# A change to a kernel

A Trainium2 kernel in raw Bass. Each change is traced through the code before it is run; then its result is given, and at the end why.

## The inputs

From the reference program:

~~~python
D_MODEL = 1024
BATCH = 1
SEQ = 256
DEPTH = 2
SC_WIDTH = D_MODEL // 2
SC_KERNEL = 3
MLA_HEADS = 8
MLA_NOPE = 64
MLA_ROPE = 32
MLA_V = 64
MLA_Q_RANK = 384
MLA_KV_RANK = 256
ROPE_BASE = 10000.0
Q_BLOCK = 128
IN_COLS = 3 * SC_WIDTH + MLA_Q_RANK + MLA_KV_RANK + MLA_ROPE
MIX_WIDTH = SC_WIDTH + MLA_HEADS * MLA_V
CONF_KERNEL = 31
CONF_WIDTH = D_MODEL
D_FF = 4 * D_MODEL
N_EVEN = (DEPTH + 1) // 2
N_ODD = DEPTH // 2
EPS = 1e-6
DEPTH_2 = 1
HEAD_DIM = 64
ROPE_THETA = 10000.0
NORM_EPS = 1e-6
NEG_INF = -1e30
DIFF_HEADS = 4
DIFF_V_DIM = 2 * HEAD_DIM
DIFF_WIDTH = DIFF_HEADS * DIFF_V_DIM
NSA_HEADS = 8
NSA_KV_GROUPS = 2
NSA_HEADS_PER_GROUP = NSA_HEADS // NSA_KV_GROUPS
NSA_WIDTH = NSA_HEADS * HEAD_DIM
KV_COLS = NSA_KV_GROUPS * HEAD_DIM
CMP_BLOCK = 32
CMP_STRIDE = 16
CMP_HIDDEN = 4 * HEAD_DIM
SLC_BLOCK = 64
SLC_TOPK = 16
WINDOW = 512
NSA_Q_BLOCK = 64
N_BRANCHES = 3
MIX_WIDTH_2 = DIFF_WIDTH + NSA_WIDTH
_drawn_inputs = setup_inputs
def setup_inputs(seed=0):
    out = dict(first_inputs(seed))
    for name, value in second_inputs(seed + 1).items():
        if name != "x":
            out[name + "_2"] = value
    return out
def setup_inputs(seed=0):
    import zlib
    import numpy as np
    out = dict(_drawn_inputs(seed))
    spreads = {}
    factors = {'even_q_norm': 8.0,
     'even_kv_norm': 7.534,
     'odd_b_pw1': 3.904,
     'odd_ln_b': 4.138,
     'lambda_q1_2': 200.0,
     'lambda_q2_2': 8.0,
     'lambda_k2_2': 8.0,
     'diff_subln_2': 3.244,
     'k_cmp_pos_2': 64.0,
     'v_cmp_pos_2': 4.585,
     'ffn_post_norm_2': 3.014,
     'lambda_k1_2': 8.0,
     'k_cmp_w1_2': 5.223,
     'k_cmp_w2_2': 5.025}
    for name, (base, spread) in spreads.items():
        noise = np.random.default_rng([zlib.crc32(name.encode()), seed]).standard_normal(out[name].shape)
        drawn = base * np.exp(spread * noise) if base else spread * noise
        out[name] = jnp.asarray(drawn.astype(out[name].dtype))
    for name, factor in factors.items():
        out[name] = (out[name] * factor).astype(out[name].dtype)
    return out
~~~

## The kernel

This version passes the check below. Parts that the changes do not touch are left out, as marked.

~~~python
from contextlib import ExitStack
import numpy as np
import concourse.bass as bass
from concourse import mybir
F32 = mybir.dt.float32
F32R = mybir.dt.float32r
BF16 = mybir.dt.bfloat16
I32 = mybir.dt.int32
ALU = mybir.AluOpType
ACT = mybir.ActivationFunctionType
AX = mybir.AxisListType.X
ds = bass.ds
P = 128
T = 256
M = T // P
D = 1024
KD = D // P
# ... lines 18 to 27 left out
FFT = 128
BLOCKS = 3
SPANS = ((0, 85), (171, 256), (85, 171))
MIDDLE = 2
assert all(b - a <= FFT - TAPS + 1 for a, b in SPANS)
HD = 64
# ... lines 34 to 52 left out
def shape_constants():
# ... lines 54 to 57 left out
    inv = (1.0 / (np.float32(10000.0) ** (np.arange(0, HD, 2, dtype=np.float32) / np.float32(HD)))).astype(np.float32)
# ... lines 59 to 73 left out
    half = np.arange(1, FFT // 2)
# ... lines 75 to 83 left out
    both = np.arange(FFT) < FFT - 2
    for i, (first, end) in enumerate(SPANS):
        at = tokens[i] - (first - CONV_PAD)
        inside = (at >= 0) & (at < FFT)
        c[:, C_FWD + i * P:C_FWD + (i + 1) * P] = np.where(inside[:, None], wave(is_sin, at), 0.0)
        at = tokens[i] - first
# ... lines 90 to 104 left out
FIRST = {}
_n = 0
for _name, _count in STAGES:
    FIRST[_name] = _n
# ... lines 109 to 114 left out
        self.eng, self.sem, self.count, self.turn, self.per = eng, sem, 0, None, 0
# ... lines 116 to 120 left out
        self.turn, self.per, self.at = turn, per, self.count
# ... lines 122 to 124 left out
        self.turn = None
def two_blocks(nc, a, out):
    with ExitStack() as ctx:
# ... lines 128 to 130 left out
        def S(name):
            if name not in sems:
                sems[name] = ctx.enter_context(nc.semaphore(name))
            return sems[name]
# ... lines 135 to 138 left out
        act_hl = sb("act_hl", [P, KD, 2 * T], F32R)
        hl2 = sb("hl2", [P, 5, 2 * T], F32R)
        nrm = sb("nrm", [P, M, D])
# ... lines 142 to 149 left out
        def AR(at, *dims, p=P, p0=0):
            n = int(np.prod(dims))
            v = arena[p0:p0 + p, at:at + n]
            if len(dims) == 2:
                return v.rearrange("p (a b) -> p a b", a=dims[0])
            if len(dims) == 3:
                return v.rearrange("p (a b c) -> p a b c", a=dims[0], b=dims[1])
            if len(dims) == 4:
                return v.rearrange("p (a b c d) -> p a b c d", a=dims[0], b=dims[1], c=dims[2])
            return v
# ... lines 160 to 166 left out
        qT, kT1 = nrm[:, :, :].rearrange("p m (h t) -> p (m h) t", h=4), AR(2048, NH, T)
        lat = AR(4104, M, QR + KVR)
        prob = [AR(at, M, T) for at in (4104, 4616, 1536)]
        probT = [AR(5128 + 512 * i, M, T) for i in range(4)]
        qf, kf = AR(6152, M, NH, QKD), AR(7688, M, NH, QKD)
        v1 = AR(9224, M, NH, VD)
# ... lines 173 to 179 stand in the diff
        taps_w = [AR(4864, D, p=TAPS, p0=p0) for p0 in (0, 64)]
        rawb = AR(5888, 2048)
        sel_raw = AR(7936, 2, P)
        pq = AR(8192, 2, D)
        eg = AR(10240, 2, T)
        bias_pw1 = hl2[:, 0:2, :].rearrange("p a n -> p (a n)")
        bias_rest = hl2[:, 2:4, :].rearrange("p a n -> p (a n)")
# ... lines 187 to 193 stand in the diff
        nqT_swap = gain[3][:, :].rearrange("p (a t) -> p a t", a=4)
        p2 = [AR(768 * i, 2, 384) for i in range(2)]
        pt2 = [AR(at, 2, 384) for at in (1536, 2304, 4096, 7168)]
# ... lines 197 to 203 left out
        t1, t2 = nrm[:, 0, :], nrm[:, 1, :]
# ... lines 205 to 207 left out
        vsel = nrm[:, 1, 0:512].rearrange("p (h d) -> p h d", h=8)
        pcT = nrm[:, 1, 512:768]
# ... lines 210 to 237 left out
        gain_col = st[:, 176:176 + KD]
# ... lines 239 to 242 left out
        rstd = st[:, 2:4]
        mhalf = st[:, 4:12]
        ss4, rs4 = st[:, 12:16], st[:, 16:20]
        mv = st[:, 20:24].rearrange("p (m c) -> p m c", m=2)
        bns = st[:, 24:48].rearrange("p (m h c) -> p m h c", m=2, h=2)
        ss8, rs8 = st[:, 48:56], st[:, 56:64]
        nmx = [st[:, 72 + 4 * i:76 + 4 * i] for i in range(2)]
        rsum = [st[:, 80 + 4 * i:84 + 4 * i] for i in range(2)]
# ... lines 251 to 257 stand in the diff
        crs = st[:, 128:144]
        VC = {}
        r = 0
        for name, n in (("ln_g", 8), ("ln_b", 8), ("sc", 12), ("kpos", 16), ("vpos", 16)):
# ... lines 262 to 264 left out
        def vcol(name, i, n=1):
            return col[:, 0, VC[name] + i:VC[name] + i + n]
        ps = ctx.enter_context(nc.psum_tensor("ps", [P, 8, 512], F32))
        ACC, UP = 0, 4
        TURN_BANK = (ACC, ACC, ACC, ACC, UP, ACC)
# ... lines 270 to 272 left out
        SPEC = 6
        FILTER = (SPEC, ACC)
        def tall_out(bank, m, width=1024):
            return ps[:, bank + 2 * m:bank + 2 * m + 2, :].rearrange("p b n -> p (b n)")[:, 0:width]
        def turned(bank, k0, n):
            v = ps[:, bank:bank + 4, :].rearrange("p b (h t) -> p (b h) t", h=2)
# ... lines 279 to 286 stand in the diff
            return turned_tile(bank, m, k0 // 4)[:, k0 % 4:k0 % 4 + n, :]
        FIRST_STEPS = ((0, 0, 2), (0, 2, 2), (1, 0, 4), (0, 4, 4), (1, 4, 2), (1, 6, 2))
        FIRST_TURNS = (0, 1, 3, 2, 4, 5)
# ... lines 290 to 303 left out
        pw2 = view_k(a["odd_w_pw2"][0])
# ... lines 305 to 328 left out
        for c, (n0, n) in enumerate(W2C):
            for j in range(4):
                k0, kn, c0, cn = (4 * (j % 2), 4, n0 + 512 * (1 - j // 2), 512) if c == 2 else (2 * j, 2, n0, n)
# ... lines 332 to 355 left out
        with nc.Block() as block:
# ... lines 357 to 487 left out
            def _(gp):
                me = Steps(gp, S("pool_step"))
                cursor = [0]
                def hi(n):
# ... lines 492 to 495 left out
                    gp.tensor_scalar(w_hi[slot_of(n)][:, 0:w], raw[slot_of(n)][:, 0:w], 1.0, 0.0,
                                     ALU.mult, ALU.add).then_inc(S("w_hi"), 1)
# ... lines 498 to 501 left out
                def hi_in_loop(n, turn, per):
# ... lines 503 to 506 left out
                    gp.tensor_scalar(w_hi[slot_of(n)][:, :], raw[slot_of(n)][:, :], 1.0, 0.0,
                                     ALU.mult, ALU.add).then_inc(S("w_hi"), 1)
# ... lines 509 to 520 left out
                def row_rsqrt(dst, sums, m, eps=EPS):
# ... lines 522 to 525 left out
                    gp.tensor_tensor(dst[:, m:m + 1], h, mhalf[:, 0:1], ALU.pow).then_inc(S("rstd"), 1)
# ... lines 527 to 544 left out
                def boundary(s, last):
# ... lines 546 to 548 left out
                    if s == 4:
                        gp.wait_ge(S("normed"), 16)
# ... lines 551 to 568 left out
                    gp.wait_ge(S("normed"), all_normed - 2)
# ... lines 570 to 578 left out
                    gp.tensor_tensor(rs_pre[:, m:m + 1], h, mhalf[:, 0:1], ALU.pow).then_inc(S("rstd"), 1)
# ... lines 580 to 686 left out
            def _(dve):
                me = Steps(dve, S("dve_step"))
                link = me.link
                tt, stt, tsc = dve.tensor_tensor, dve.scalar_tensor_tensor, dve.tensor_scalar
# ... lines 691 to 714 left out
                def act_lo(src, k0, n, count, scale=1.0):
                    dve.wait_ge(S("act_hi"), count)
                    dst, high = act_hl[:, k0:k0 + n, T:2 * T], act_hl[:, k0:k0 + n, 0:T].bitcast(F32)
                    if scale == 1.0:
                        tt(dst, src, high, ALU.subtract).then_inc(S("act_lo"), 1)
                    else:
                        stt(dst, src, scale, high, ALU.mult, ALU.subtract).then_inc(S("act_lo"), 1)
                norms, rsts, outs, ssqs = [0], [0], [0], [0]
                his = [0]
# ... lines 724 to 726 left out
                half = (slice(0, 512), slice(512, D))
# ... lines 728 to 732 left out
                        dve.wait_ge(S("tile_out"), outs[0] + 1)
# ... lines 734 to 782 left out
                def low_half(m, bank, k0):
                    n = TILE_STEP[m]
                    his[0] += 1
                    dve.wait_ge(S("act_hi"), his[0])
                    k = slice(k0, k0 + n)
                    tt(act_hl[:, k, T + m * P:T + (m + 1) * P], turned_part(bank, m, k0, n),
                       act_hl[:, k, m * P:(m + 1) * P].bitcast(F32), ALU.subtract).then_inc(S("act_lo"), 1)
# ... lines 790 to 864 left out
                def first_low(i):
                    m, k0, n = FIRST_STEPS[i]
                    his[0] += 1
                    dve.wait_ge(S("act_hi"), his[0])
# ... lines 869 to 871 left out
                    ins.then_inc(S("act_lo"), 1)
                dve.wait_ge(S("gain_turned"), 1)
                dve.tensor_copy(gain_col, ps[:, UP + 2, 0:KD]).then_inc(S("gain_col"), 1)
# ... lines 875 to 902 left out
                for i, quarter in enumerate((0.25, 0.0)):
# ... lines 904 to 911 left out
                    tsc(red, red, -3.1415925, None, ALU.max).then_inc(S("angles"), 1)
# ... lines 913 to 943 left out
                for i, (k, n) in enumerate(((0, 2), (2, 2), (4, 1))):
                    dve.wait_ge(S("lat_hi"), i + 1)
                    tt(hl2[:, k:k + n, T:2 * T], turned(ACC, k, n), hl2[:, k:k + n, 0:T].bitcast(F32),
                       ALU.subtract).then_inc(S("lat_lo"), 1)
# ... lines 948 to 996 left out
                tt(gate_b, gate_b, gate_c, ALU.mult).then_inc(S("ya"), 1)
# ... lines 998 to 1025 left out
                def mlp(n0, s):
# ... lines 1027 to 1057 left out
                    hidden_lo(MLP_BLOCKS - 1, act_hl)
# ... lines 1059 to 1061 left out
                def gated(b):
                    for m in range(M):
                        dve.wait_ge(S("gate_tanh"), 2 * b + m + 1)
                        stt(nrm[:, m, T * b:T * b + T], eg[:, m, :], 1.0, ps[:, PW_BANKS[b][m], 0:T], ALU.add, ALU.mult)\
                            .then_inc(S("u"), 1)
                def filtered(b):
                    for i, blks in enumerate((slice(0, 2), slice(2, 3))):
# ... lines 1069 to 1088 stand in the diff
                lo_until(n + 3)
                for b in range(4):
                    gated(b)
                    lo_until(n + 2 * b + 4)
                    filtered(b)
                    if b == 0:
# ... lines 1095 to 1141 stand in the diff
                def tab(c, m, *shape):
                    v = cst[:, c + 64 * m:c + 64 * m + 64]
                    for _ in shape:
# ... lines 1145 to 1149 left out
                for m in range(M):
                    tables = cst[:, C_COS:C_COS + 256].rearrange("p (a m d) -> p a m d", a=2, m=M)[:, :, m]
                    link(tsc(tables, tables, mix_factor[:, m:m + 1], None, ALU.mult))
                piece_done(n + 3)
                kd = tok2.rearrange("p (m a g u d) -> p m a g u d", m=2, a=4, g=2, u=2)
                for m in range(M):
                    src = tall_out(ACC, m, 768).rearrange("p (a v g d) -> p a v g d", a=3, v=2, g=2)[:, :, 0]
# ... lines 1157 to 1162 left out
                tsc(gates[:, :, :], gates[:, :, :], 1.0, 0.5, ALU.add, ALU.mult).then_inc(S("gates"), 1)
# ... lines 1164 to 1224 left out
                def compressed_kv():
                    dve.wait_ge(S("cmp_kv"), 1)
                    tsc(kcT, kc_ps, 0.5, None, ALU.mult).then_inc(S("kcT"), 1)
# ... lines 1228 to 1230 left out
                def compressed_shift():
# ... lines 1232 to 1240 left out
                    tt(pcv, pcv, cmx.unsqueeze(2).to_broadcast([P, 16, 15]), ALU.subtract).then_inc(S("cshift"), 1)
# ... lines 1242 to 1278 left out
                for j in range(2):
                    his[0] += 1
                    dve.wait_ge(S("act_hi"), his[0])
                    stt(act_hl[:, 2 * j:2 * j + 2, T:2 * T], turned(ACC + 2, 2 * j, 2), subln,
                        act_hl[:, 2 * j:2 * j + 2, 0:T].bitcast(F32), ALU.mult, ALU.subtract).then_inc(S("act_lo"), 1)
# ... lines 1284 to 1294 left out
                def silu_gate(i, first=False):
# ... lines 1296 to 1307 left out
                    tt(hb[:, 0:2, :], gsum, usum, ALU.mult).then_inc(S("ff_hidden"), 1)
# ... lines 1309 to 1335 left out
            def _(act):
# ... lines 1337 to 1344 left out
                his = [0]
                def piece_done(n, turn=0, per=0):
                    act.wait_ge(S("pe_piece"), turn * per + n + 1)
                def act_high(src, k0, n, scale=1.0):
                    f(act_hl[:, k0:k0 + n, 0:T], src, ACT.Copy, scale=scale).then_inc(S("act_hi"), 1)
                turns, outs = [0], [0]
                def hi(n):
# ... lines 1352 to 1356 left out
                    f(w_hi[slot_of(n)][:, 0:w], raw[slot_of(n)][:, 0:w], ACT.Copy).then_inc(S("w_hi"), pieces_at(n))
# ... lines 1358 to 1362 left out
                def post_square(m, h, last):
                    if m == 0 and h == 0:
                        outs[0] += 1
                        act.wait_ge(S("tile_out"), outs[0])
                    elif m == 0:
                        act.wait_ge(S("gained"), outs[0])
                    elif h == 0:
                        act.wait_ge(S("half_out"), outs[0])
# ... lines 1371 to 1375 left out
                def high_tile(m, bank):
                    n = TILE_STEP[m]
                    for k0 in range(0, KD, n):
                        turns[0] += 1
                        act.wait_ge(S("turned"), turns[0])
                        f(act_hl[:, k0:k0 + n, m * P:(m + 1) * P], turned_part(bank, m, k0, n), ACT.Copy)\
                            .then_inc(S("act_hi"), 1)
# ... lines 1383 to 1428 left out
                def first_high(i):
# ... lines 1430 to 1433 left out
                    ins.then_inc(S("act_hi"), 1)
                def second_piece_half(j):
# ... lines 1436 to 1438 left out
                    f(w_hi[1][:, c], raw[1][:, c], ACT.Copy).then_inc(S("w_hi" if j else "front_hi"), 1)
# ... lines 1440 to 1472 left out
                for c0, c1, i in ((0, QR, 0), (QR, QR + KVR, 2)):
                    for m in range(M):
                        f(lat[:, m, c0:c1], ps[:, ACC + 2 * m + i // 2, 0:c1 - c0], ACT.Square,
                          scale=1.0 / (c1 - c0) ** 0.5, accum_out=ss4[:, i + m:i + m + 1]).then_inc(S("lat_ssq"), 1)
# ... lines 1477 to 1482 left out
                for i, (k, n) in enumerate(((0, 2), (2, 2), (4, 1))):
                    act.wait_ge(S("lat_turned"), i + 1)
                    f(hl2[:, k:k + n, 0:T], turned(ACC, k, n), ACT.Copy).then_inc(S("lat_hi"), 1)
# ... lines 1486 to 1490 left out
                for m in range(M):
                    src = tall_out(ACC, m, NH * QKD).rearrange("p (h d) -> p h d", h=NH)[:, :, 0:NOPE]
                    f(qf[:, m, :, 0:NOPE], src, ACT.Copy).then_inc(S("q_nope"), 1)
# ... lines 1494 to 1497 left out
                f(kf[:, 0, :, 0:NOPE], kv_0[:, :, 0:NOPE], ACT.Copy).then_inc(S("kv_0"), 1)
                def queries_copied(j):
                    act.wait_ge(S("q_turned"), j + 1)
                    f(qT[0:QKD, 2 * j:2 * j + 2, :], ps[0:QKD, ACC + j, :].rearrange("p (h t) -> p h t", h=2),
                      ACT.Copy, scale=float(QKD) ** -0.5).then_inc(S("qT"), 1)
# ... lines 1503 to 1549 left out
                def mlp(n0, s):
# ... lines 1551 to 1561 left out
                    def hidden_hi(i, turn, dst=hl2, js=range(2)):
                        for j in js:
# ... lines 1564 to 1566 left out
                            f(dst[:, 2 * j:2 * j + 2, 0:T], hb[:, 2 * j:2 * j + 2, :], ACT.Copy).then_inc(S("hid_hi"), 1)
# ... lines 1568 to 1577 left out
                    if s == 0:
# ... lines 1579 to 1581 left out
                        f(bias_pw1, rawb[:, 0:1024], ACT.Copy).then_inc(S("bias_hi"), 1)
                    (boundary if s == 0 else boundary_later)(2 * s + 2, n0 + 4 * MLP_BLOCKS - 1)
                mlp(FIRST["mlp0"], 0)
                def filter_out(j):
                    act.wait_ge(S("pq"), j + 1)
                    f(pq[:, j, :], ps[:, FILTER[j]:FILTER[j] + 2, :].rearrange("p b n -> p (b n)"), ACT.Copy)\
# ... lines 1588 to 1591 left out
                f(bias_rest, rawb[:, 1024:2048], ACT.Copy).then_inc(S("bias_hi"), 1)
                for b in range(4):
                    piece_done(FIRST["pw1"] + 2 * b + 1)
                    for m in range(M):
                        if b:
                            act.wait_ge(S("u"), 2 * b - 1 + m)
                        f(eg[:, m, :], ps[:, PW_BANKS[b][m], T:2 * T], ACT.Tanh, scale=0.5).then_inc(S("gate_tanh"), 1)
# ... lines 1599 to 1635 stand in the diff
                hi(n + 4)
                hi(n + 5)
                hi(n + 6)
                act.wait_ge(S("mix_factor"), 1)
                act.wait_ge(S("roped"), 1)
                for m in range(M):
                    src = tall_out(ACC, m)[:, 0:792]
                    scale = mix_factor[:, m:m + 1]
                    f(vsw[:, m, :, :], src[:, 256:768].rearrange("p (a v n) -> p a v n", a=2, v=2)[:, :, 1, :], ACT.Copy,
                      scale=scale)
                    f(gates[:, m, :], src[:, 768:792], ACT.Tanh, scale=half_factor[:, m:m + 1])
                    kd = tok2.rearrange("p (m a g u d) -> p m a g u d", m=2, a=4, g=2, u=2)
                    for u in range(2):
                        ins = f(kd[:, m, 3, :, u, :], src[:, 128:256].rearrange("p (g d) -> p g d", g=2), ACT.Copy, scale=scale)
# ... lines 1650 to 1662 left out
                for j in range(4):
                    act.wait_ge(S("dqk_turned"), j + 1)
                    f(dqkT[:, 2 * j:2 * j + 2, :], ps[:, UP + j, :].rearrange("p (h t) -> p h t", h=2), ACT.Copy,
                      scale=HD ** -0.5 if j < 2 else 1.0).then_inc(S("dqkT"), 1)
                def hidden_out():
                    piece_done(FIRST["cmp"] + 3)
                    f(hpre, cmp_ps, ACT.Copy).then_inc(S("hpre"), 1)
                def queries_turned(swap):
                    for j in range(2):
                        act.wait_ge(S("nq_turned"), 2 * swap + j + 1)
                        f((nqT, nqT_swap)[swap][:, 2 * j:2 * j + 2, :], ps[:, ACC + 2 + j, :].rearrange("p (h t) -> p h t", h=2), ACT.Copy,
                          scale=HD ** -0.5).then_inc(S("nqT"), 1)
                def diff_out(u):
                    act.wait_ge(S("att_out"), u + 1)
                    scale = [rinv[u % 4][:, 2 * m:2 * m + 1] for m in range(M)]
# ... lines 1678 to 1695 left out
                def probs_turned(u):
# ... lines 1697 to 1701 left out
                    if u < DH:
                        f(pt2[u % 2][:, 0, :], ps[:, UP + 2, 0:384], ACT.Copy).then_inc(S("att_pT"), 1)
                    else:
                        f(pt2[(u - DH) % 4], ps[:, 4:6, 0:384], ACT.Copy).then_inc(S("att_pT"), 1)
# ... lines 1706 to 1712 left out
                for m in range(M):
                    f(dv[:, m, :], ps[:, ACC + m, :], ACT.Copy, scale=mix_factor[:, m:m + 1]).then_inc(S("dv"), 1)
# ... lines 1715 to 1722 left out
                f(hid_th, hid_ps, ACT.Tanh, scale=0.5).then_inc(S("hid_tanh"), 1)
# ... lines 1724 to 1757 left out
                def gate_half(i, turn):
# ... lines 1759 to 1767 left out
                    if turn is None:
                        act.wait_ge(S("spread"), 1)
                        f(factor_row, ps[:, ACC, 0:T], ACT.Copy).then_inc(S("factor_row"), 1)
                    act.wait_ge(S("ff_arg"), i + 1)
                    f(esum, esum, ACT.Tanh, scale=0.5).then_inc(S("ff_tanh"), 1)
                def ff_hi(i, dst=hl2):
                    act.wait_ge(S("ff_hidden"), i + 1)
                    f(dst[:, 0:2, 0:T], hb[:, 0:2, :], ACT.Copy, scale=0.5).then_inc(S("ff_hi"), 1)
# ... lines 1776 to 1790 left out
            def _(pe):
                def mm(o, l, r, start, stop):
                    return pe.matmul(o, l, r, start=start, stop=stop, skip_group_check=True)
                def turn(o, src):
                    return pe.transpose(o, src, ident[0:src.shape[0], 0:src.shape[0]])
                def keep_warm(bank, n):
                    for _ in range(n):
                        mm(ps[:, bank, :], mask_id[:, :], mask_neg[:, :].unsqueeze(1).to_broadcast([P, 4, P]), True, True)
# ... lines 1799 to 1802 left out
                def wide(n, bank, lhs_k0, moving, first, last, k, cols, turn_=0, per=0, read=None, out=None):
# ... lines 1804 to 1806 left out
                    for c0 in range(0, cols // P, 2):
                        if read:
                            pe.wait_ge(S(read[0]), read[1 + c0 // 2])
# ... lines 1810 to 1824 left out
                def tall(n, bank, lhs, lhs_k0, first, last, k, cols, turn_=0, per=0, tiles=range(M), free=True, half=None, apart=2, split=512, low_last=False, k_waits=None):
                    if low_last:
                        pe.wait_ge(S("w_hi"), n + 1)
                    else:
                        arrived(n, turn_, per)
                    wh = w_hi[slot_of(n)][:, 0:k * cols].rearrange("p (k n) -> p k n", k=k)
                    wl = w_lo[slot_of(n)][:, 0:k * cols].rearrange("p (k n) -> p k n", k=k)
                    for parts in ((0, 2), (1,)) if low_last else ((0, 1, 2),):
                        if parts == (1,):
                            arrived(n, turn_, per)
                        for kk in range(k):
                            if k_waits:
                                need_lows(k_waits[kk])
                            for m in tiles:
                                h = lhs[:, lhs_k0 + kk, m * P:(m + 1) * P]
                                l = lhs[:, lhs_k0 + kk, T + m * P:T + (m + 1) * P]
                                for part in parts:
                                    lt, w = ((h, wh), (h, wl), (l, wh))[part]
                                    for j, c0 in enumerate(range(0, cols, split)):
                                        if half is not None and j != half:
                                            continue
                                        c1 = min(cols, c0 + split)
                                        ins = mm(ps[:, bank + apart * m + j, 0:c1 - c0], lt, w[:, kk, c0:c1],
                                                 first and kk == 0 and part == 0, last and kk == k - 1 and part == 2)
                    if free:
                        ins.then_inc(S("pe_piece"), 1)
                    return ins
                def tall_by_tile(n, lhs, first=False, waits=None, turn_bank=None):
                    for j, (src, k0) in enumerate(lhs):
                        if waits and waits[j]:
                            pe.wait_ge(S(waits[j][0]), waits[j][1])
                        ins = tall(n + j, ACC, src, k0, first and j == 0, j == len(lhs) - 1, 2, 1024, tiles=(0,), free=False)
                    ins.then_inc(S("tile_out"), 1)
                    for h in range(2):
                        for j, (src, k0) in enumerate(lhs):
                            if h == 1 and j == len(lhs) - 1 and turn_bank is not None:
                                turn_m(turn_bank, 0)
                            ins = tall(n + j, ACC, src, k0, first and j == 0, j == len(lhs) - 1, 2, 1024, tiles=(1,),
                                       free=h == 1, half=h)
                        if h == 0:
                            ins.then_inc(S("half_out"), 1)
                normed, lows = [0], [0]
                def turn_half(bank, m, j):
                    normed[0] += 1
                    pe.wait_ge(S("normed"), normed[0])
# ... lines 1870 to 1872 left out
                def turn_m(bank, m):
                    for j in range(2):
                        turn_half(bank, m, j)
# ... lines 1876 to 1884 left out
                def wide_by_tile(n, turn_bank, out=False):
# ... lines 1886 to 1892 left out
                    for m in range(M):
                        if m == 1:
                            turn_half(turn_bank, 1, 1)
                        for h in range(2):
                            pe.wait_ge(S("w_hi"), n + h + 1)
                            wh = pv_hl(w_hi, n + h)
                            for kk in range(4):
                                if (m, h, kk) == (0, 1, 2):
                                    turn_half(turn_bank, 1, 0)
                                tile_lows(m, 4 * h + kk)
                                for c in range(4):
                                    ins = mm(by_tile(ps[:, UP + c, :], m), wh[:, kk, c * P:(c + 1) * P],
                                             by_tile(act_hl[:, 4 * h + kk, :], m), m == 0 and h == 0 and kk == 0, False)
                    for c in (0, 2):
                        arrived(n)
                        low_part(n, slice(0, T), (c, c + 1))
                        arrived(n + 1)
                        ins = low_part(n + 1, slice(0, T), (c, c + 1))
                        if c == 2:
# ... lines 1912 to 1936 stand in the diff
                def turn_x(i):
                    m, k0, n = FIRST_STEPS[i]
                    pe.wait_ge(S(f"x_in{m}"), 16)
# ... lines 1940 to 1946 left out
                def first_highs(h, kk, m):
                    wh, k = pv_hl(w_hi, n + h), 4 * h + kk
                    pe.wait_ge(S("front_hi" if kk < 2 else "w_hi"), h + 1)
                    need_lows(next(i + 1 for i, (m_, k0, n_) in enumerate(FIRST_STEPS) if m_ == m and k0 <= k < k0 + n_))
# ... lines 1951 to 1966 left out
                turn(ps[:, UP + 2, 0:KD], gain_rows).then_inc(S("gain_turned"), 1)
# ... lines 1968 to 1984 left out
                for j, (k, kn) in enumerate(TALL_K):
                    tall(FIRST["w_in_tall"] + j, ACC, act_hl, k, j == 0, j == 2, kn, A_COLS, split=QR)
                    if j == 1:
                        pe.wait_ge(S("rstd"), 2)
# ... lines 1989 to 2088 left out
                tall_by_tile(FIRST["w_out"] + 1, [(act_hl, 2), (act_hl, 4), (act_hl, 6)],
                             waits=[("act_lo", lows[0] + 4), None, ("act_lo", lows[0] + 6)], turn_bank=TURN_BANK[1])
                lows[0] += 6
                def mlp(n0, s):
# ... lines 2093 to 2095 left out
                    def up(n, i, per, turn_=None):
                        free = ("up_read", 2 * blocks + 2 * i + 1, 2 * blocks + 2 * i + 2)
# ... lines 2098 to 2115 left out
                    tall_by_tile(n0 + 4 * last + 1, [(hl2, 2), (act_hl, 0), (act_hl, 2)],
                                 waits=[None, ("hid_lo", done + 1), ("hid_lo", done + 2)],
                                 turn_bank=TURN_BANK[2 * s + 2])
# ... lines 2119 to 2140 left out
                def filter_of(j):
                    for h in range(2):
                        ins = mm(ps[:, FILTER[j] + h, :], taps_t[h][:, j, :], taps_w[h][:, 512 * h:512 * h + 512], True, True)
                    ins.then_inc(S("pq"), 1)
                def forward(b):
# ... lines 2146 to 2148 left out
                    else:
                        pe.wait_ge(S("zz"), 2 * b)
                    for blk in range(BLOCKS):
                        if blk == MIDDLE:
                            pe.wait_ge(S("u_mid"), 2 * b + 2)
                        src = u_mid if blk == MIDDLE else nrm[:, blk, T * b:T * b + T]
                        ins = mm(ps[:, SPEC + blk // 2, T * (blk % 2):T * (blk % 2) + T], fwd_t[:, blk, :], src,
# ... lines 2156 to 2182 stand in the diff
                        pe.wait_ge(S("dft_in"), 16 * 18)
                        filter_of(0)
                        turn_m(ACC, 1)
# ... lines 2186 to 2199 left out
                lows[0] += TILE_LOWS
                for b in range(4):
# ... lines 2202 to 2210 left out
                    forward(b)
                    if b < 3:
                        pw(b + 1, 1)
# ... lines 2214 to 2224 stand in the diff
                    w = pv((w_hi, w_lo)[low], n + j)
                    for kk in range(2):
                        at = act_hl[:, 2 * j + kk, :]
                        for t0 in (0,) if low else (0, T):
                            lt = at[:, t0 + m * P:t0 + (m + 1) * P]
                            for i, (c0, c1) in enumerate(((0, 512), (512, 792))):
                                ins = mm(ps[:, ACC + 2 * m + i, 0:c1 - c0], lt, w[:, kk, c0:c1],
# ... lines 2232 to 2478 left out
                tall_by_tile(FIRST["w_out_2"] + 1, [(act_hl, 2), (act_hl, 4), (act_hl, 6)],
                             waits=[None, None, ("act_lo", lows[0])], turn_bank=TURN_BANK[5])
                f0 = FIRST["ffn"]
                def gate_up(n, i, per):
                    free = ("ff_sum", 2 * i + 1, 2 * i + 2)
# ... lines 2484 to 2505 left out
                tenth(0).then_inc(S("tile_out"), 1)
                tenth(1, 0).then_inc(S("half_out"), 1)
# ... lines 2508 to 2523 left out
~~~

## The check

Each version is built for the chip and then run in the instruction-level simulator with its race detector on. The run must end, and the outputs must be finite and agree with the reference within bounds. A version can fail by a data race, a semaphore race, a deadlock, NaN or inf, wrong values, a read of memory that it has not written, or a refusal by the build. The simulator fills memory that was never written with NaN and refuses most reads of bytes that still belong to an earlier tile.

## Change 1, to the kernel above

~~~diff
--- before.py
+++ after.py
@@ -173,7 +173,7 @@
         rows = AR(9224, 3, P)
         rt = AR(10248, NH, ROPE)
         rt2 = AR(10504, M, ROPE)
-        zz = [AR(1536 * i, 2, BLOCKS, T) for i in range(2)]
+        zz = [AR(at, 2, BLOCKS, T) for at in (0, 1536, 4608, 6144)]
         fwd_t, inv_t = AR(3072, BLOCKS, P), AR(3456, 2 * BLOCKS, P)
         u_mid = AR(4224, T)
         taps_t = [AR(4608, 2, P, p=TAPS, p0=p0) for p0 in (0, 64)]
@@ -187,7 +187,7 @@
         bias_pw2, bias_dw = bias_rest[:, 0:512], bias_rest[:, 512:1024]
         sel = hl2[:, 4, 0:2 * P].rearrange("p (i t) -> p i t", i=2)
         zb = AR(0, 8, T)
-        eb = AR(7152, 8, T)
+        eb = AR(8192, 8, T)
         tok2 = AR(0, 2048)
         nqt = [v.rearrange("p (a b d) -> p a b d", a=4, b=3) for v in (
             gain[0][:, 0:768], AR(7168, 768))]
@@ -251,7 +251,7 @@
         rinv = [st[:, at:at + 4] for at in (88, 92, 64, 68)]
         subln = st[:, 172:173]
         ln_shift = st[:, 173:174]
-        Z_GROUPS = ((0, 1), (1, 1), (2, 2), (4, 2), (6, 2))
+        Z_GROUPS = ((0, 0, 2), (0, 2, 2), (1, 0, 2), (0, 4, 4), (1, 2, 2), (1, 4, 4))
         cf = [st[:, 96 + 4 * i:100 + 4 * i] for i in range(2)]
         lam4 = st[:, 106:110]
         cmx = st[:, 112:128]
@@ -279,8 +279,14 @@
             return v[:, k0:k0 + n, :]
         TILE_STEP = (4, 4)
         TILE_LOWS = sum(KD // n for n in TILE_STEP)
-        def z_bank(k):
-            return ps[:, UP + k % 4, T * (k // 4):T * (k // 4) + T]
+        def z_bank(m, k):
+            return ps[:, UP + 2 * (k // 4) + k % 2, P * (2 * m + k // 2 % 2):P * (2 * m + k // 2 % 2) + P]
+        def z_part(v, g):
+            m, k0, kn = Z_GROUPS[g]
+            return v[:, k0:k0 + kn, m * P:(m + 1) * P]
+        def z_sum(g):
+            m, k0, kn = Z_GROUPS[g]
+            return 4 * m + (k0 + kn) // 2
         def turned_tile(bank, m, j):
             return ps[:, bank + 2 * m + j, :].rearrange("p (k t) -> p k t", k=4)
         def turned_part(bank, m, k0, n):
@@ -1069,20 +1075,18 @@
                         dve.wait_ge(S("fwd"), 2 * b + i + 1)
                         if i == 0:
                             dve.wait_ge(S("pq_out"), 2)
-                            if b >= 2:
-                                dve.wait_ge(S("inv"), 2 * (b - 2) + 2)
                         n = blks.stop - blks.start
                         spec = ps[:, SPEC + i, 0:n * T].rearrange("p (k t) -> p k t", k=n)
                         for j in range(2):
                             filt = pq[:, j, T * b:T * b + T].unsqueeze(1).to_broadcast([P, n, T])
-                            ins = tt(zz[b % 2][:, j, blks, :], spec, filt, ALU.mult)
+                            ins = tt(zz[b][:, j, blks, :], spec, filt, ALU.mult)
                         ins.then_inc(S("zz"), 1)
                 def bias_low(i, dst):
                     dve.wait_ge(S("bias_hi"), i + 1)
                     tt(dst[64:P, :], rawb[64:P, 1024 * i:1024 * i + 1024], dst[64:P, :].bitcast(F32),
                        ALU.subtract).then_inc(S("bias_lo"), 1)
                 def row_stats(m, h):
-                    dve.wait_ge(S("inv"), 2 * (2 * h + 1) + m + 1)
+                    dve.wait_ge(S("inv"), 2 * m + h + 1)
                     link(dve.bn_stats(bns[:, m, h, :], ps[:, ACC + 2 * m + h, :]))
                 n = FIRST["pw1"]
                 bias_low(0, bias_pw1)
@@ -1095,47 +1099,54 @@
                         bias_low(1, bias_rest)
                     lo_until(n + 2 * b + 5)
                 row_stats(0, 0)
-                row_stats(1, 0)
-                for m in range(M):
+                def moments(m):
                     row_stats(m, 1)
                     dve.bn_aggr(mv[:, m, :], bns[:, m, :, :]).then_inc(S("ln_stats"), 1)
-                def layer_norm(m, c0, c1):
-                    return tsc(nrm[:, m, c0:c1], tall_out(ACC, m)[:, c0:c1], mv[:, m, 0:1], rstd[:, m:m + 1],
-                               ALU.subtract, ALU.mult)
+                def layer_norm(m, h):
+                    c = slice(512 * h, 512 * h + 512)
+                    tsc(nrm[:, m, c], tall_out(ACC, m)[:, c], mv[:, m, 0:1], rstd[:, m:m + 1], ALU.subtract, ALU.mult)\
+                        .then_inc(S("normed"), 1)
+                def z_odd(m, k):
+                    dve.wait_ge(S("z_turned"), 2 * m + k // 4 + 1)
+                    tsc(zb[:, k, m * P:(m + 1) * P], z_bank(m, k), vcol("ln_g", k), vcol("ln_b", k), ALU.mult, ALU.add)\
+                        .then_inc(S("z_odd"), 1)
+                def silu(g):
+                    dve.wait_ge(S("z_tanh"), g + 1)
+                    stt(z_part(zb, g), z_part(eb, g), 1.0, z_part(zb, g), ALU.add, ALU.mult).then_inc(S("silu"), 1)
+                def z_low(g):
+                    m = Z_GROUPS[g][0]
+                    his[0] += 1
+                    dve.wait_ge(S("act_hi"), his[0])
+                    stt(z_part(act_hl[:, :, T:2 * T], g), z_part(zb, g), 0.5, z_part(act_hl[:, :, 0:T], g).bitcast(F32),
+                        ALU.mult, ALU.subtract).then_inc(S("act_lo"), 1)
+                moments(0)
+                row_stats(1, 0)
                 dve.wait_ge(S("ln_rstd"), 1)
-                layer_norm(0, 0, 512).then_inc(S("normed"), 1)
+                layer_norm(0, 0)
+                layer_norm(0, 1)
+                z_odd(0, 1)
+                z_odd(0, 3)
+                silu(0)
+                moments(1)
+                z_low(0)
+                silu(1)
+                z_low(1)
+                z_odd(0, 5)
+                z_odd(0, 7)
                 dve.wait_ge(S("ln_rstd"), 2)
                 tsc(ln_shift, mv[:, 1, 0:1], rstd[:, 1:2], -1.0, ALU.mult, ALU.mult).then_inc(S("ln_shift"), 1)
-                layer_norm(0, 512, D).then_inc(S("normed"), 1)
-                def z_odd(k):
-                    dve.wait_ge(S("z_turned"), k + 1)
-                    tsc(zb[:, k, :], z_bank(k), vcol("ln_g", k), vcol("ln_b", k), ALU.mult, ALU.add)\
-                        .then_inc(S("z_odd"), 1)
-                def silu(g):
-                    k0, kn = Z_GROUPS[g]
-                    dve.wait_ge(S("z_tanh"), g + 1)
-                    stt(zb[:, k0:k0 + kn, :], eb[:, k0:k0 + kn, :], 1.0, zb[:, k0:k0 + kn, :], ALU.add, ALU.mult)\
-                        .then_inc(S("silu"), 1)
-                def z_low(g):
-                    k0, kn = Z_GROUPS[g]
-                    his[0] += 1
-                    act_lo(zb[:, k0:k0 + kn, :], k0, kn, his[0], 0.5)
-                z_odd(1)
-                dve.wait_ge(S("normed_1"), 2)
-                layer_norm(1, 768, D).then_inc(S("normed_last"), 1)
-                z_odd(3)
-                silu(0)
-                silu(1)
-                z_low(0)
+                z_odd(1, 1)
+                z_odd(1, 3)
                 silu(2)
-                z_low(1)
-                z_odd(5)
                 z_low(2)
                 silu(3)
-                z_odd(7)
                 z_low(3)
                 silu(4)
                 z_low(4)
+                z_odd(1, 5)
+                z_odd(1, 7)
+                silu(5)
+                z_low(5)
                 lo_until(FIRST["pw2"] + 3)
                 boundary_later(3, FIRST["mlp1"] - 1)
                 mlp(FIRST["mlp1"], 1)
@@ -1599,37 +1610,41 @@
                     for m, half in enumerate((slice(64, P), slice(0, 64))):
                         act.wait_ge(S("u"), 2 * b + m + 1)
                         f(u_mid[half, :], nrm[half, m, T * b:T * b + T], ACT.Copy).then_inc(S("u_mid"), 1)
+                def z_even(m, k):
+                    act.wait_ge(S("z_turned"), 2 * m + k // 4 + 1)
+                    f(zb[:, k, m * P:(m + 1) * P], z_bank(m, k), ACT.Identity, bias=vcol("ln_b", k), scale=vcol("ln_g", k))\
+                        .then_inc(S("z"), 1)
+                def z_tanh(g):
+                    act.wait_ge(S("z"), z_sum(g))
+                    act.wait_ge(S("z_odd"), z_sum(g))
+                    f(z_part(eb, g), z_part(zb, g), ACT.Tanh, scale=0.5).then_inc(S("z_tanh"), 1)
+                def z_high(g):
+                    act.wait_ge(S("silu"), g + 1)
+                    f(z_part(act_hl[:, :, 0:T], g), z_part(zb, g), ACT.Copy, scale=0.5).then_inc(S("act_hi"), 1)
+                z_even(0, 0)
+                z_tanh(0)
+                z_even(0, 2)
+                z_high(0)
+                z_tanh(1)
+                z_high(1)
+                z_even(0, 4)
+                z_even(0, 6)
                 act.wait_ge(S("ln_shift"), 1)
-                for h in (slice(0, 512), slice(512, 768)):
+                for h in (slice(0, 512), slice(512, D)):
                     f(nrm[:, 1, h], tall_out(ACC, 1)[:, h], ACT.Identity, bias=ln_shift, scale=rstd[:, 1:2])\
                         .then_inc(S("normed_1"), 1)
-                def z_even(k):
-                    act.wait_ge(S("z_turned"), k + 1)
-                    f(zb[:, k, :], z_bank(k), ACT.Identity, bias=vcol("ln_b", k), scale=vcol("ln_g", k))\
-                        .then_inc(S("z"), 1)
-                def z_tanh(g):
-                    k0, kn = Z_GROUPS[g]
-                    act.wait_ge(S("z"), (k0 + kn - 1) // 2 + 1)
-                    act.wait_ge(S("z_odd"), (k0 + kn) // 2)
-                    f(eb[:, k0:k0 + kn, :], zb[:, k0:k0 + kn, :], ACT.Tanh, scale=0.5).then_inc(S("z_tanh"), 1)
-                def z_high(g):
-                    k0, kn = Z_GROUPS[g]
-                    act.wait_ge(S("silu"), g + 1)
-                    act_high(zb[:, k0:k0 + kn, :], k0, kn, 0.5)
-                z_even(0)
-                z_tanh(0)
-                z_even(2)
-                z_tanh(1)
-                z_high(0)
+                z_even(1, 0)
                 z_tanh(2)
-                z_high(1)
-                z_even(4)
+                z_even(1, 2)
                 z_high(2)
                 z_tanh(3)
-                z_even(6)
                 z_high(3)
                 z_tanh(4)
                 z_high(4)
+                z_even(1, 4)
+                z_even(1, 6)
+                z_tanh(5)
+                z_high(5)
                 boundary_later(3, FIRST["mlp1"] - 1)
                 mlp(FIRST["mlp1"], 1)
                 n = FIRST["w_in_2"]
@@ -1912,25 +1927,20 @@
                             ins.then_inc(S("pe_piece"), 2)
                         elif out:
                             ins.then_inc(S("front_out"), 1)
-                def turn_normed():
-                    for k in range(KD):
-                        for m in range(M):
-                            if k == 0:
-                                keep_warm(SPEC + 1, 10 if m == 0 else 4)
-                            if m == 0:
-                                pe.wait_ge(S("normed"), normed[0] + k // 4 + 1)
-                            elif k < 6:
-                                pe.wait_ge(S("normed_1"), k // 4 + 1)
-                            else:
-                                pe.wait_ge(S("normed_last"), 1)
-                            if m == 1 and k in (4, 6):
-                                for b in (range(3) if k == 4 else (3,)):
-                                    mm(ps[:, ACC + b, :], sel[:, b % 2, :], bias_pw2, True, False)
-                            if m == 0 and k >= 4:
-                                pe.wait_ge(S("z_odd" if k % 2 else "z"), k // 2 - 1)
-                            ins = turn(z_bank(k)[:, m * P:(m + 1) * P], nrm[:, m, k * P:(k + 1) * P])
-                        ins.then_inc(S("z_turned"), 1)
-                    normed[0] += 2
+                def turn_z(m, j):
+                    if m == 0:
+                        normed[0] += 1
+                        pe.wait_ge(S("normed"), normed[0])
+                    else:
+                        pe.wait_ge(S("normed_1"), j + 1)
+                        pe.wait_ge(S("z"), 2 * j + 2)
+                        pe.wait_ge(S("z_odd"), 2 * j + 2)
+                    for k in range(4 * j, 4 * j + 4):
+                        ins = turn(z_bank(m, k), nrm[:, m, k * P:(k + 1) * P])
+                    ins.then_inc(S("z_turned"), 1)
+                def pw2_bias(m):
+                    for j in range(2):
+                        mm(ps[:, ACC + 2 * m + j, :], sel[:, j, :], bias_pw2, True, False)
                 def need_lows(n):
                     pe.wait_ge(S("act_lo"), n)
                 pe.wait_ge(S("blank"), 1)
@@ -2156,27 +2166,26 @@
                                  blk in (0, MIDDLE), True)
                         if blk:
                             ins.then_inc(S("fwd"), 1)
+                def direct(b, m):
+                    q, at = b // 2, T * (b % 2)
+                    for j in range(2):
+                        ins = mm(ps[:, ACC + 2 * m + q, at:at + T], inv_t[:, 2 * m + j, :], zz[b][:, j, m, :], False, True)
+                    return ins
                 def inverse(b):
                     q, at = b // 2, T * (b % 2)
                     if b % 2 == 0:
                         pe.wait_ge(S("bias_lo"), 2)
                         for m in range(M):
                             mm(ps[:, ACC + 2 * m + q, :], sel[:, q, :], bias_dw, True, False)
-                    def direct(m):
-                        for j in range(2):
-                            ins = mm(ps[:, ACC + 2 * m + q, at:at + T], inv_t[:, 2 * m + j, :], zz[b % 2][:, j, m, :],
-                                     False, True)
-                        return ins
                     pe.wait_ge(S("zz"), 2 * b + 1)
-                    direct(0)
+                    direct(b, 0)
                     pe.wait_ge(S("zz"), 2 * b + 2)
                     for j in range(2):
                         for m, half in enumerate((slice(64, P), slice(0, 64))):
                             ins = mm(ps[half, ACC + 2 * m + q, at:at + T], inv_t[:, 2 * MIDDLE + j, half],
-                                     zz[b % 2][:, j, MIDDLE, :], False, True)
-                            if j and m == 0:
+                                     zz[b][:, j, MIDDLE, :], False, True)
+                            if b % 2 and j and m == 0:
                                 ins.then_inc(S("inv"), 1)
-                    direct(1).then_inc(S("inv"), 1)
                 n = FIRST["pw1"]
                 for m in range(M):
                     if m == 1:
@@ -2214,11 +2223,36 @@
                     if b:
                         inverse(b - 1)
                 inverse(3)
-                turn_normed()
-                tall(FIRST["pw2"], ACC, act_hl, 0, False, False, 2, 1024, k_waits=(lows[0] + 1, lows[0] + 2))
-                tall_by_tile(FIRST["pw2"] + 1, [(act_hl, 2), (act_hl, 4), (act_hl, 6)],
-                             waits=[("act_lo", lows[0] + j) for j in (3, 4, 5)], turn_bank=TURN_BANK[3])
-                lows[0] += 5
+                direct(0, 1)
+                direct(1, 1).then_inc(S("inv"), 1)
+                direct(2, 1)
+                turn_z(0, 0)
+                direct(3, 1).then_inc(S("inv"), 1)
+                turn_z(0, 1)
+                pw2_bias(0)
+                def pw2(j, m, half=None, free=False):
+                    return tall(FIRST["pw2"] + j, ACC, act_hl, 2 * j, False, j == 3, 2, 1024, tiles=(m,), free=free, half=half)
+                need_lows(lows[0] + 1)
+                pw2(0, 0)
+                turn_z(1, 0)
+                need_lows(lows[0] + 2)
+                pw2(1, 0)
+                turn_z(1, 1)
+                pw2_bias(1)
+                need_lows(lows[0] + 3)
+                pw2(0, 1, free=True)
+                need_lows(lows[0] + 4)
+                pw2(2, 0)
+                pw2(3, 0).then_inc(S("tile_out"), 1)
+                for h in range(2):
+                    for j in range(1, 4):
+                        need_lows(lows[0] + (5 if j == 1 else 6))
+                        if h and j == 3:
+                            turn_m(TURN_BANK[3], 0)
+                        ins = pw2(j, 1, half=h, free=h == 1)
+                    if h == 0:
+                        ins.then_inc(S("half_out"), 1)
+                lows[0] += 6
                 mlp(FIRST["mlp1"], 1)
                 n = FIRST["w_in_2"]
                 def narrow(j, m, low):
~~~

### Trace

1. The diff in order.
 - `zz` goes from two buffers to four, at arena columns 0, 1536, 4608, 6144, each 2·3·256 = 1536 wide.
 - `eb` moves from 7152 to 8192.
 - `Z_GROUPS` becomes six (m, k0, kn) groups. `z_bank(m, k)`, `z_part` and `z_sum` are new.
 - DVE `filtered` drops its `inv` wait and indexes `zz[b]`. `row_stats` waits `inv` 2m+h+1.
 - The DVE and ACT norm/silu sequences are redone per token tile. `normed_last` goes; `normed_1` now counts halves of nrm[:, 1].
 - PE: `turn_normed` is replaced by `turn_z` and `pw2_bias`. `direct(b, 1)` is deferred, and the pw2 matmuls are reordered with waits on six `act_lo` increments.

2. Arena overlaps of the new `zz`. zz[2] covers 4608..6144: taps_t (4608..4864), taps_w (4864..5888) and the first 256 columns of rawb. zz[3] covers 6144..7680, inside rawb (5888..7936). Can zz[2] overwrite taps still in use? `filtered` at i = 0 waits `pq_out` ≥ 2. That increment follows ACT's copy, which waits `pq`, set on the last `filter_of` matmul, so the taps reads are finished. Are rawb reads finished? ACT's two bias copies increment `bias_hi`. DVE `bias_low(0)` waits 1 and `bias_low(1)`, at b = 0, waits 2. Both precede filtered(2) on DVE, and their own reads of rawb are covered through PE: inverse(0) waits `bias_lo` ≥ 2 before forward(2), whose `fwd` filtered(2) waits for. sel_raw starts at 7936, beyond 7680. The old reuse wait covered two buffers shared by four b values; with four distinct buffers it has no object.

3. `zb` (0..2048) lies over zz[0] and part of zz[1]. PE issues direct(0,1), direct(1,1), direct(2,1), then turn_z(0,0), whose last transpose increments `z_turned`. The Trainium skill's TensorE page says matmuls complete in program order, so z_turned ≥ 1 means zz[0] and zz[1] are no longer read. direct(3,1) comes later but reads zz[3], outside zb and outside eb (8192..10240). `eb` equals pq exactly. pq's last reader is filtered(3) on DVE, and z_tanh(0) on ACT waits `z_odd` ≥ 1, produced later on DVE. eg at 10240 is not touched.

4. Does ACT's `u_mid` write depend on the removed wait? For b, ACT waits `u` 2b+1. gated(b) follows filtered(b-1), which waited `fwd` 2b, so the earlier u_mid matmul had completed.

5. `inv` counts. inverse(1) gives 1 at the j=1, m=0 middle matmul, inverse(3) gives 2, direct(1,1) gives 3, direct(3,1) gives 4.
 - (0,0) waits 1: bank 0 has bias, direct(0,0), direct(1,0) and both middle parts.
 - (0,1) waits 2: bank 1, likewise.
 - (1,0) waits 3: bank 2 with both deferred products. direct(2,1), which may run during that read, writes bank 3.
 - (1,1) waits 4: bank 3.
 The deferred products use start=False on banks opened whole by the bias matmul, so they add.

6. PSUM for z. k 0..3 use banks 4,5 and k 4..7 use 6,7. Columns are 0,128 for m=0 and 256,384 for m=1: sixteen disjoint tiles. Even k (ACT) sit in banks 4,6, odd k (DVE) in 5,7, so those engines never share a bank here. turn_z(1,0) could collide with m=0 readers of banks 4,5, but it waits `z` ≥ 2 and `z_odd` ≥ 2. turn_z(1,1) waits 4 and 4, exactly the m=0 reads of 6,7. The first turn_z into 4..7 follows `zz` ≥ 8, by which DVE has read the spectra and the gated products.

7. Banks 0..3 being reopened. pw2_bias(0) follows turn_z(0,1), which has waited on both `normed` increments, hence all DVE reads of banks 0,1. pw2_bias(1) follows turn_z(1,1), which waited `normed_1` ≥ 2. ACT has then read banks 2,3, and DVE's statistics precede `ln_shift`. sel j and banks 2m+j match the old b%2 pairing.

8. First trips for deadlock. DVE: moments(0) needs inv 2; row_stats(1,0) needs inv 3, issued before PE's first wait on `normed`. layer_norm(0,0) releases turn_z(0,0), z_turned = 1. z_odd(0,1) gives z_odd 1, z_even(0,0) gives z 1; z_sum(0)=1 admits z_tanh(0), then silu(0), z_high(0). moments(1) needs inv 4: direct(3,1) directly follows turn_z(0,0). Then z_low(0), silu(1) after z_tanh(1) with z_sum 2, and z_low(1).

9. Middle trip. z_odd(0,5) and (0,7) need z_turned 2, from turn_z(0,1). ACT z_even(0,4),(0,6) make z = 4, then it waits `ln_shift`, which DVE issues after ln_rstd 2. normed_1 1 lets turn_z(1,0) run, z_turned 3. z_even(1,0) makes z 5, z_odd(1,1) makes 5, z_sum(2)=5. Group 3 needs 4 of each, group 4 needs 6; z_even(1,2) and z_odd(1,3) supply them.

10. Last trip. turn_z(1,1) needs act_lo +2 and normed_1 2, giving z_turned 4. z counts reach 8, z_sum(5)=8, then silu 6 and z_low(5). ACT orders z_high(2), z_tanh(3), z_high(3), z_tanh(4), z_high(4), which meets DVE's silu/low pairs without a cycle.

11. Does pw2(1,0), now ahead of turn_z(1,1), need a weight that DVE prepares only after z_low(5)? pw1 has 8 pieces, so FIRST["pw2"] = pw1+8. The loop's last `lo_until(n + 2 * b + 5)` is pw1+11 = pw2+3, already equal to the later call. Pieces 0..2 are therefore ready under either bound convention. The body of lo_until is left out. Piece 3 is first needed by pw2(3,0), which follows turn_z(1,1), so even a late conversion could be reached.

12. Operands of pw2. Lows 1..6 are (m0,k0-1), (m0,k2-3), (m1,k0-1), (m0,k4-7), (m1,k2-3), (m1,k4-7). The waits +1, +2, +3, +4, +5, +6 match each matmul. Each z_low waited its act_hi, covering the highs. `pe_piece` gets four increments in piece order, as before. tile_out follows all m=0 parts, half_out all of column half 0 of m=1. `lows` +6 matches six `his` and six ACT increments. `normed` still gains two, so Pool's absolute waits such as 16 keep their meaning.

13. Same-engine reads and legality. silu reads DVE's z_odd output behind z_tanh, which waited z_odd. z_low reads silu's output behind act_hi, whose producer waited silu. z_tanh waits its own engine's `z`. `ln_shift` reads mv behind ln_rstd 2. Each DVE instruction has one PSUM tensor input, and the slices are ordinary three-dimensional patterns.

14. Weighing. No printed line gives a fault. The riskiest new access is the write of zb over zz[0] and zz[1] after the deferred products, closed by `ins.then_inc(S("z_turned"), 1)` behind direct(0,1) and direct(1,1) on PE. What remains open lies in omitted lines: DMA loads into the arena, and any other waiter on `inv`, `z_turned` or `act_hi`. The forecast is a pass.

Verdict before the run: it passes the check (chance of passing: 83 in 100).

### Result

The version passed the check. It also gave the right result on a Trainium2 chip.

## Why change 1 passed

A near version failed with a data race:

~~~text
PsumBankConflict: PSUM bank conflict (core 0): Activation READ(ps) and the earlier DVE READ(ps) both use PSUM bank 4, partitions 0-31, and nothing orders them: the earlier instruction is DVE instruction #312 and engine Activation is only synchronized with DVE instructions through #309.
[cut]
~~~

From that version to this one:

~~~diff
--- before.py
+++ after.py
@@ -281,5 +281,5 @@
         TILE_LOWS = sum(KD // n for n in TILE_STEP)
         def z_bank(m, k):
-            return ps[:, UP + 2 * m + k // 4, P * (k % 4):P * (k % 4) + P]
+            return ps[:, UP + 2 * (k // 4) + k % 2, P * (2 * m + k // 2 % 2):P * (2 * m + k // 2 % 2) + P]
         def z_part(v, g):
             m, k0, kn = Z_GROUPS[g]
@@ -1132,8 +1132,8 @@
                 silu(1)
                 z_low(1)
+                z_odd(0, 5)
+                z_odd(0, 7)
                 dve.wait_ge(S("ln_rstd"), 2)
                 tsc(ln_shift, mv[:, 1, 0:1], rstd[:, 1:2], -1.0, ALU.mult, ALU.mult).then_inc(S("ln_shift"), 1)
-                z_odd(0, 5)
-                z_odd(0, 7)
                 z_odd(1, 1)
                 z_odd(1, 3)
@@ -1628,10 +1628,10 @@
                 z_tanh(1)
                 z_high(1)
+                z_even(0, 4)
+                z_even(0, 6)
                 act.wait_ge(S("ln_shift"), 1)
                 for h in (slice(0, 512), slice(512, D)):
                     f(nrm[:, 1, h], tall_out(ACC, 1)[:, h], ACT.Identity, bias=ln_shift, scale=rstd[:, 1:2])\
                         .then_inc(S("normed_1"), 1)
-                z_even(0, 4)
-                z_even(0, 6)
                 z_even(1, 0)
                 z_tanh(2)
@@ -1934,4 +1934,6 @@
                     else:
                         pe.wait_ge(S("normed_1"), j + 1)
+                        pe.wait_ge(S("z"), 2 * j + 2)
+                        pe.wait_ge(S("z_odd"), 2 * j + 2)
                     for k in range(4 * j, 4 * j + 4):
                         ins = turn(z_bank(m, k), nrm[:, m, k * P:(k + 1) * P])
@@ -2234,8 +2236,8 @@
                 pw2(0, 0)
                 turn_z(1, 0)
+                need_lows(lows[0] + 2)
+                pw2(1, 0)
                 turn_z(1, 1)
                 pw2_bias(1)
-                need_lows(lows[0] + 2)
-                pw2(1, 0)
                 need_lows(lows[0] + 3)
                 pw2(0, 1, free=True)
~~~

The easiest place to break was the read of the transposed tiles by two engines at once: ACT takes even k in `z_even`, DVE odd k in `z_odd`, both released by the same `z_turned`. The near version had `UP + 2 * m + k // 4`, which puts m=0, k 0..3 all in bank 4. Its message names exactly that: an Activation READ and a DVE READ of bank 4, unordered. The pair is likely `z_even(0, 0)` and `z_odd(0, 3)`: `z_turned` ≥ 1 carries order only from the first `layer_norm` (likely #309), and three DVE instructions later stands `z_odd(0, 3)` (likely #312).

The passing line `UP + 2 * (k // 4) + k % 2` gives ACT banks 4 and 6 and DVE banks 5 and 7. The rule, that two engines may not touch one bank and quadrant together, reads included, comes from the message and agrees with the Trainium skill's PSUM page.

The new map makes m=0 and m=1 share each bank, so PE could transpose into a bank still being read. `pe.wait_ge(S("z"), 2 * j + 2)` and its `z_odd` twin hold it until the m=0 reads finish: 2 each for banks 4 and 5, 4 each for 6 and 7. The parity map without those two waits is not run.

The trace in hindsight. The forecast was right. Step 6 decided it, giving both the parity split and the `z`/`z_odd` waits of `turn_z(1, j)`; step 14 ranked the zb-over-zz overlap as riskiest, though the near failure was the bank sharing that step 6 closed. A false statement, in step 13: "Each DVE instruction has one PSUM tensor input"; `silu` and `z_low` have none, `z_odd` and `layer_norm` one. The recounts of `inv` (1 to 4), `z_sum` (1, 2, 5, 4, 6, 8) and the six lows hold. Step 11 rested on the left-out `lo_until` and `STAGES`, and step 14 left other waiters and arena loads open; the simulator pass settles those for the checker, and the chip run separately gave the right result.

To carry over. When tiles in PSUM are split between ScalarE and VectorE readers behind one semaphore, compute the bank of each engine's tiles, and if a new map reuses a bank for a later tile, check that the TensorE write waits for both readers.
